# A change to a kernel

A Trainium2 kernel in Tile for eight cores. Each change is traced through the code before it is run; then its result is given, and at the end why.

## The inputs

From the reference program:

~~~python
D_MODEL = 1024
BATCH = 1
SEQ = 512
DEPTH = 1
HEAD_DIM = 64
MIX_WIDTH = D_MODEL
GROUP_WIDTH = MIX_WIDTH // 4
CONV_WIDTH = 3
POOL_WINDOWS = (2, 4, 8, 16)
POOL_GROUP = GROUP_WIDTH // len(POOL_WINDOWS)
DSA_HEADS = GROUP_WIDTH // HEAD_DIM
IDX_HEADS = 8
IDX_DIM = 64
DSA_TOPK_MAX = 256
MOBA_HEADS = GROUP_WIDTH // HEAD_DIM
MOBA_BLOCK = 256
MOBA_TOPB_MAX = 3
REL_BUCKETS = 32
REL_MAX_DIST = 128
N_ATTN_HEADS = DSA_HEADS + MOBA_HEADS
D_FF = -(-8 * D_MODEL // (3 * 256)) * 256
PLE_DIM = 256
Q_BLOCK = 128
MOBA_Q_BLOCK = 64
RMS_EPS = 1e-6
SPLIT_SIZES = (GROUP_WIDTH, GROUP_WIDTH, GROUP_WIDTH,
               GROUP_WIDTH,
               GROUP_WIDTH, GROUP_WIDTH, GROUP_WIDTH, IDX_HEADS * IDX_DIM, IDX_DIM, IDX_HEADS,
               GROUP_WIDTH, GROUP_WIDTH, GROUP_WIDTH)
IN_COLS = sum(SPLIT_SIZES)
kernel_name = "hybrid_conv_pool_dsa_moba_trunk"
_drawn_inputs = setup_float32
def setup_float32(seed: int = 0) -> dict:
    key = jax.random.key(0)
    ks = jax.random.split(key, 20)
    f32 = jnp.float32
    def nrm(k, shape, scale):
        return jax.random.normal(k, shape, f32) * scale
    def gain(k, shape):
        return 1.0 + 0.05 * jax.random.normal(k, shape, f32)
    return {
        "x": nrm(ks[0], (BATCH, SEQ, D_MODEL), 1.0),
        "p": nrm(ks[1], (DEPTH, BATCH, SEQ, PLE_DIM), 1.0),
        "rel_bias": nrm(ks[2], (N_ATTN_HEADS, REL_BUCKETS), 0.5),
        "g_mix_pre": gain(ks[3], (DEPTH, D_MODEL)),
        "w_in": nrm(ks[4], (DEPTH, D_MODEL, IN_COLS), D_MODEL ** -0.5),
        "conv_w": nrm(ks[5], (DEPTH, CONV_WIDTH, GROUP_WIDTH), CONV_WIDTH ** -0.5),
        "pool_w": nrm(ks[6], (DEPTH, len(POOL_WINDOWS), POOL_GROUP, POOL_GROUP), POOL_GROUP ** -0.5),
        "pool_scale": gain(ks[7], (DEPTH, GROUP_WIDTH)),
        "w_out": nrm(ks[8], (DEPTH, MIX_WIDTH, D_MODEL), MIX_WIDTH ** -0.5),
        "g_mix_post": gain(ks[9], (DEPTH, D_MODEL)),
        "g_ffn_pre": gain(ks[10], (DEPTH, D_MODEL)),
        "w_gate_up": nrm(ks[11], (DEPTH, D_MODEL, 2 * D_FF), D_MODEL ** -0.5),
        "w_down": nrm(ks[12], (DEPTH, D_FF, D_MODEL), D_FF ** -0.5),
        "g_ffn_post": gain(ks[13], (DEPTH, D_MODEL)),
        "g_ple": gain(ks[14], (DEPTH, D_MODEL)),
        "w_ple_gate": nrm(ks[15], (DEPTH, D_MODEL, D_MODEL), D_MODEL ** -0.5),
        "w_ple_proj": nrm(ks[16], (DEPTH, PLE_DIM, D_MODEL), PLE_DIM ** -0.5),
    }
def setup_float32(seed=0):
    import zlib
    import numpy as np
    out = dict(_drawn_inputs(seed))
    spreads = {}
    factors = {'g_ple': 23.858}
    for name, (base, spread) in spreads.items():
        noise = np.random.default_rng([zlib.crc32(name.encode()), seed]).standard_normal(out[name].shape)
        drawn = base * np.exp(spread * noise) if base else spread * noise
        out[name] = __import__('jax').numpy.asarray(drawn.astype(out[name].dtype))
    for name, factor in factors.items():
        out[name] = (out[name] * factor).astype(out[name].dtype)
    return out
def setup_inputs():
    return {k: jnp.asarray(v).astype(jnp.bfloat16) for k, v in setup_float32(0).items()}
~~~

## The kernel

This version passes the check below.

~~~python
import math
import ml_dtypes
import numpy as np
import concourse.bass as bass
from concourse import mybir
from concourse.replica_groups import get_cc_xor_peer_info
F32 = mybir.dt.float32
BF = mybir.dt.bfloat16
I32 = mybir.dt.int32
ALU = mybir.AluOpType
AF = mybir.ActivationFunctionType
AX = mybir.AxisListType.X
GRP = [list(range(8))]
NEG = -1.0e30
EPS = 1e-6
def input_shard_spec():
    return {}
def _bucket(n):
    n = np.maximum(n, 0)
    nf = np.maximum(n, 1).astype(np.float32)
    large = 16 + (np.log(nf / np.float32(16)) / np.float32(math.log(8.0)) * np.float32(16)).astype(np.int32)
    return np.where(n < 16, n, np.minimum(large, 31))
def _consts():
    bf = ml_dtypes.bfloat16
    c = {}
    i = np.arange(1024)
    d = 511 - i
    oh = np.zeros((33, 1024), np.float32)
    oh[_bucket(d), i] = 1.0
    oh[:, d < 0] = 0.0
    oh[32, d < 0] = NEG
    c["oh"] = oh.astype(bf)
    e64 = np.eye(64, dtype=np.float32)
    z = np.zeros((64, 64), np.float32)
    j64 = e64[::-1]
    j2 = np.block([[j64, z], [z, j64]])
    e0 = np.block([[e64, e64], [z, z]])
    e1 = np.block([[z, z], [e64, e64]])
    st = np.concatenate([e64, e64], 0)
    c["mats"] = np.concatenate([j2, e0, e1, st], 1).astype(bf)
    cm = np.zeros((8, 128, 256), np.float32)
    for h in range(2):
        s = 2 * np.arange(256) + h
        for k in range(8):
            t = 64 * k + np.arange(64)
            cm[k, 64 * h:64 * h + 64] = np.where(s[None] <= t[:, None], 1e-30, NEG)
    c["cm"] = cm.reshape(1024, 256).astype(bf)
    ic = np.zeros((8, 128, 2, 64), np.float32)
    for k in range(8):
        t = 64 * k + np.arange(64)
        for g, w in enumerate((2, 4, 8, 16)):
            ic[k, (g % 2) * 64:(g % 2) * 64 + 64, g // 2] = 1.0 / np.minimum(t + 1, w)
    c["ic"] = ic.reshape(1024, 128)
    return c
def kernel(tc, ins, outs):
    nc = tc.nc
    with (
        tc.sbuf_pool(name="sb", bufs=1) as P,
        tc.sbuf_pool(name="wk", bufs=2) as W,
        tc.psum_pool(name="ps", bufs=1) as PS,
        tc.tile_pool(name="dr", bufs=1, space=bass.MemoryType.DRAM) as DR,
        tc.manual_schedule(),
    ):
        _body(tc, nc, ins, outs[0], P, W, PS, DR)
def _body(tc, nc, ins, out, P, W, PS, DR):
    consts = {k: nc.inline_tensor(v, name="k_" + k) for k, v in _consts().items()}
    V, S, G, T = nc.vector, nc.scalar, nc.gpsimd, nc.tensor
    x, w_in = ins["x"][0], ins["w_in"][0]
    def bank(i, name, dt=F32):
        return PS.tile([128, 512 if dt == F32 else 1024], dt, name=name, tag=f"b{i}")
    def sb(name, shape, dt=BF, tag=None):
        return P.tile(shape, dt, name=name, tag=tag or name)
    def after(dma, inst):
        tc.add_manual_dep(dma.ins, inst.ins.name,
                          mybir.DependencyInfo(mybir.DependencyClass.Sync, mybir.DependencyReason.DATA),
                          reason="hold the load back")
    gpr = sb("gpr", [8, 128])
    S.dma_start(out=gpr[:], in_=ins["g_mix_pre"][0].rearrange("(k p) -> k p", p=128))
    relb = sb("relb", [8, 32])
    S.dma_start(out=relb[:], in_=ins["rel_bias"][:, :])
    oh = sb("oh", [33, 1024])
    S.dma_start(out=oh[:], in_=consts["oh"][:, :])
    S.preload_act_table_set("natural_log_exp_and_others")
    wkd = w_in.rearrange("(k p) f -> p k f", p=128)
    xa = sb("xa", [128, 4, 1024], tag="big0")
    for j in range(4):
        nc.sync.dma_start(out=xa[:, j, :], in_=x[128 * j:128 * j + 128, :])
    wik = sb("wik", [128, 8, 72])
    nc.sync.dma_start(out=wik[:], in_=wkd[:, :, 2304:2376])
    wiq = sb("wiq", [128, 8, 512], tag="big1")
    for q in range(4):
        nc.sync.dma_start(out=wiq[:, 2 * q:2 * q + 2], in_=wkd[:, 2 * q:2 * q + 2, 1792:2304])
    pid = nc.sync.partition_id()
    cm = sb("cm", [128, 256])
    nc.sync.dma_start(out=cm[:], in_=consts["cm"][bass.ds(pid * 128, 128), :])
    ones = sb("ones", [128, 128])
    G.memset(ones[:], 1.0)
    idt = sb("idt", [128, 128])
    G.affine_select(out=idt[:], in_=ones[:], pattern=[[-1, 128]], compare_op=ALU.is_equal, fill=0.0, base=0,
                    channel_multiplier=1)
    ident = idt[:]
    onesf = sb("onesf", [128, 128], F32)
    G.memset(onesf[:], 32.0)
    nhalf = sb("nhalf", [128, 1], F32)
    G.memset(nhalf[:], -0.5)
    qs = sb("qs", [128, 1], F32)
    G.memset(qs[:], 1.0)
    G.memset(qs[0:64], 0.125)
    zwin = sb("zwin", [128, 8, 80])
    G.memset(zwin[:, 0, 0:16], 0.0)
    eps = sb("eps", [128, 1], F32)
    G.memset(eps[:], EPS)
    ext = sb("ext", [128, 129], F32)
    G.memset(ext[:, 0:1], 3.0e38)
    bext = sb("bext", [128, 129], F32)
    G.memset(bext[:, 0:1], 3.0e38)
    relT = sb("relT", [33, 8])
    G.memset(relT[32:33, :], 1.0)
    blk = sb("blk", [128, 128])
    G.memset(blk[:], 0.0)
    for h in range(2):
        G.memset(blk[64 * h:64 * h + 64, 64 * h:64 * h + 64], 1.0)
    code = sb("code", [128, 256], I32)
    for h in range(2):
        G.iota(code[64 * h:64 * h + 64, :], pattern=[[-2, 256]], base=511 - h, channel_multiplier=0)
    def warm(i, n):
        w = bank(i, "warm")
        for _ in range(n):
            T.matmul(w[:, 0:128], lhsT=ones[:], rhs=ones[:], start=True, stop=True)
    tpid = T.partition_id()
    own = bass.ds(tpid * 64, 64)
    warm(7, 18)
    pg = bank(4, "pg", BF)
    T.transpose(pg[:, 0:8], gpr[:], ident[0:8, 0:8])
    gp = sb("gp", [128, 8], F32)
    V.tensor_copy(out=gp[:], in_=pg[:, 0:8])
    prl = bank(6, "prl", BF)
    T.transpose(prl[0:32, 0:8], relb[:], ident[0:8, 0:8])
    S.copy(out=relT[0:32, :], in_=prl[0:32, 0:8])
    ss = sb("ss", [128, 4], F32)
    rs = sb("rs", [128, 4], F32)
    rsx = sb("rsx", [128, 4], F32)
    junk = sb("junk", [128, 1024])
    junk2 = sb("junk2", [128, 1024])
    xg = sb("xg", [128, 8, 512])
    pik = bank(5, "pik")
    PXB = ((0, 0, 0, 0, 1, 1, 2, 2), (3, 3, 3, 3, 4, 4, 7, 7))
    PXO = (0, 1, 2, 3, 0, 1, 0, 1)
    px = {}
    def sumsq(j, eng):
        if eng is V:
            V.scalar_tensor_tensor(out=junk2[:], in0=xa[:, j, :], scalar=1.0, in1=xa[:, j, :], op0=ALU.mult,
                                   op1=ALU.mult, accum_out=ss[:, j:j + 1])
        else:
            S.activation(out=junk[:], in_=xa[:, j, :], func=AF.Square, accum_out=ss[:, j:j + 1])
        G.tensor_scalar(out=ss[:, j:j + 1], in0=ss[:, j:j + 1], scalar1=1024 * EPS, scalar2=None, op0=ALU.add)
        G.tensor_tensor(out=rs[:, j:j + 1], in0=ss[:, j:j + 1], in1=nhalf[:], op=ALU.pow)
        G.tensor_scalar(out=rsx[:, j:j + 1], in0=rs[:, j:j + 1], scalar1=32.0, scalar2=None, op0=ALU.mult)
    def pxs(h, k):
        b = PXB[h][k]
        if b not in px:
            px[b] = bank(b, f"pxt{b}", BF)
        return px[b], 256 * PXO[k]
    def turn(j):
        for k in range(8):
            t, o = pxs(j // 2, k)
            o += 128 * (j % 2)
            T.transpose(t[:, o:o + 128], xa[:, j, 128 * k:128 * k + 128], ident)
    def evac(h):
        for k in range(8):
            t, o = pxs(h, k)
            src, o = t[:, o:o + 256], xg[:, k, 256 * h:256 * h + 256]
            if k < 6:
                V.tensor_scalar(out=o, in0=src, scalar1=gp[:, k:k + 1], scalar2=None, op0=ALU.mult)
            else:
                S.activation(out=o, in_=src, func=AF.Identity, scale=gp[:, k:k + 1])
    def ikmm(h):
        sl = slice(256 * h, 256 * h + 256)
        for k in range(8):
            T.matmul(pik[0:64, sl], lhsT=wik[:, k, 0:64], rhs=xg[:, k, sl], start=k == 0, stop=k == 7,
                     skip_group_check=True)
    def rbc(j):
        dg = sb(f"dg{j}", [128, 128], F32)
        V.tensor_scalar(out=dg[:], in0=ident, scalar1=rs[:, j:j + 1], scalar2=None, op0=ALU.mult)
        T.matmul(prs[:, 128 * j:128 * j + 128], lhsT=onesf[:], rhs=dg[:], start=True, stop=True)
    turn(0)
    sumsq(0, V)
    turn(1)
    sumsq(1, S)
    sumsq(2, S)
    pb = bank(6, "pb")
    for h in range(2):
        T.matmul(pb[64 * h:64 * h + 8, :], lhsT=relT[:], rhs=oh[:, 512 * h:512 * h + 512], start=True, stop=True)
    evac(0)
    turn(2)
    turn(3)
    ikmm(0)
    sumsq(3, S)
    evac(1)
    piw, piq = bank(1, "piw"), bank(2, "piq")
    def ikk(ks):
        for k in ks:
            T.matmul(pik[0:64, 256:512], lhsT=wik[:, k, 0:64], rhs=xg[:, k, 256:512], start=k == 0, stop=k == 7,
                     skip_group_check=True)
        for k in ks:
            T.matmul(piw[0:64, 0:8], lhsT=xg[:, k, own], rhs=wik[:, k, 64:72], start=k == 0, stop=k == 7)
    def iqk(k):
        for m in range(4):
            T.matmul(piq[:, 64 * m:64 * m + 64], lhsT=wiq[:, k, 128 * m:128 * m + 128], rhs=xg[:, k, own],
                     start=k == 0 and m == 0, stop=k == 7, skip_group_check=True)
    ikk(range(8))
    ikf = sb("ikf", [64, 512], F32)
    S.copy(out=ikf[:], in_=pik[0:64, :])
    bvs = sb("bvs", [8, 1024])
    for h in range(2):
        S.copy(out=bvs[:, 512 * h:512 * h + 512], in_=pb[64 * h:64 * h + 8, :])
    iw = sb("iw", [128, 8], F32)
    S.copy(out=iw[0:64], in_=piw[0:64, 0:8])
    S.copy(out=iw[64:128], in_=piw[0:64, 0:8])
    prs = bank(0, "prs")
    for j in range(4):
        rbc(j)
    for k in range(8):
        iqk(k)
    ik = sb("ik", [64, 512])
    V.tensor_tensor(out=ik[:].rearrange("p (h i) -> p i h", h=2), in0=ikf[:].rearrange("p (i h) -> p i h", h=2),
                    in1=prs[0:64].rearrange("p (i h) -> p i h", h=2), op=ALU.mult)
    rB = sb("rB", [128, 512], F32)
    S.copy(out=rB[:], in_=prs[:])
    warm(6, 6)
    iq = [sb(f"iq{h}", [64, 4, 64]) for h in range(2)]
    S.copy(out=iq[0][:].rearrange("p m f -> p (m f)"), in_=piq[0:64, 0:256])
    V.tensor_copy(out=iq[1][:].rearrange("p m f -> p (m f)"), in_=piq[64:128, 0:256])
    D = sb("D", [128, 4, 64])
    for h in range(2):
        sl = slice(64 * h, 64 * h + 64)
        G.tensor_tensor(out=D[sl], in0=idt[sl, sl].unsqueeze(1).to_broadcast([64, 4, 64]),
                        in1=iw[sl, h::2].unsqueeze(2).to_broadcast([64, 4, 64]), op=ALU.mult)
    bvd = DR.tile([8, 1024], BF, name="bvd")
    hoff = pid * 64 + (pid >= 4) * 1096
    wqkv = sb("wqkv", [128, 8, 3, 64])
    for j in range(3):
        nc.sync.dma_start(out=wqkv[:, :, j, :], in_=wkd[:, :, bass.ds(hoff + 1024 + 256 * j, 64)])
    wz = sb("wz", [128, 8, 128])
    nc.sync.dma_start(out=wz[:], in_=wkd[:, :, bass.ds(pid * 128, 128)])
    nc.sync.dma_start(out=bvd[:], in_=bvs[:])
    mats = sb("mats", [128, 448])
    nc.sync.dma_start(out=mats[:], in_=consts["mats"][:, :])
    J2, E0, E1, st2 = mats[:, 0:128], mats[:, 128:256], mats[:, 256:384], mats[:, 384:448]
    xo = sb("xo", [64, 1024])
    nc.sync.dma_start(out=xo[:], in_=x[bass.ds(pid * 64, 64), :])
    ic = sb("ic", [128, 2, 64], F32)
    nc.sync.dma_start(out=ic[:].rearrange("p a b -> p (a b)"), in_=consts["ic"][bass.ds(pid * 128, 128), :])
    pown = sb("pown", [64, 256])
    nc.sync.dma_start(out=pown[:], in_=ins["p"][0, 0, bass.ds(pid * 64, 64), :])
    wpp = sb("wpp", [128, 2, 1024])
    nc.sync.dma_start(out=wpp[:], in_=ins["w_ple_proj"][0].rearrange("(k p) f -> p k f", p=128))
    wo = sb("wo", [128, 8, 1024])
    wod = ins["w_out"][0].rearrange("(k p) f -> p k f", p=128)
    vecs = sb("vecs", [40, 128])
    for n, g in enumerate(("g_mix_post", "g_ffn_pre", "g_ffn_post", "g_ple")):
        nc.sync.dma_start(out=vecs[8 * n:8 * n + 8], in_=ins[g][0].rearrange("(k p) -> k p", p=128))
    nc.sync.dma_start(out=vecs[32:34], in_=ins["pool_scale"][0].rearrange("(k p) -> k p", p=128))
    nc.sync.dma_start(out=vecs[34:40], in_=ins["conv_w"][0].rearrange("w (k p) -> (w k) p", p=128))
    hb = sb("hb", [128, 4, 512])
    bap = bvd[:]
    for h in range(2):
        nc.sync.dma_start(out=hb[64 * h:64 * h + 64],
                          in_=bass.AP(bap.tensor, bap.offset + h * 1024 + 448 - pid * 64,
                                      [[1, 64], [2048, 4], [1, 512]]))
    pw = sb("pw", [128, 2, 64])
    for h in range(2):
        nc.sync.dma_start(out=pw[64 * h:64 * h + 64], in_=ins["pool_w"][0].rearrange("(j g) c d -> g c j d", g=2)[h])
    psc = bank(0, "psc")
    T.matmul(psc[:, 0:256], lhsT=ident, rhs=cm[:], start=True, stop=False, skip_group_check=True)
    rls = []
    for m in range(4):
        rl = sb(f"rl{m}", [128, 512])
        for n, (i, a, b) in enumerate((((3, 0, 512),), ((4, 0, 512),), ((7, 0, 512),), ((6, 0, 256), (1, 256, 512)))[m]):
            pl = bank(i, "pl")
            for h in range(2):
                T.matmul(pl[64 * h:64 * h + 64, 0:b - a], lhsT=iq[h][:, m, :], rhs=ik[:, a:b], start=True, stop=True)
            if (m + n) % 2:
                V.tensor_scalar(out=rl[:, a:b], in0=pl[:, 0:b - a], scalar1=0.0, scalar2=None, op0=ALU.max)
            else:
                S.activation(out=rl[:, a:b], in_=pl[:, 0:b - a], func=AF.Relu)
        rls.append(rl)
    pqk = bank(5, "pqk")
    def qkmm(ks):
        for k in ks:
            T.matmul(pqk[:], lhsT=wqkv[:, k, 0:2, :], rhs=xg[:, k, :], start=k == 0, stop=k == 7)
    qkmm(range(0, 1))
    for m in range(4):
        for h in range(2):
            T.matmul(psc[64 * h:64 * h + 64, 0:256], lhsT=D[:, m, :], rhs=rls[m][:, 256 * h:256 * h + 256],
                     start=False, stop=m == 3, skip_group_check=True)
    sc = sb("sc", [128, 256], F32)
    V.scalar_tensor_tensor(out=sc[:].bitcast(I32), in0=psc[:, 0:256].bitcast(I32), scalar=-512, in1=code[:],
                           op0=ALU.bitwise_and, op1=ALU.bitwise_or)
    wrk = sb("wrk", [128, 256], F32)
    bq = sb("bq", [128, 1], F32)
    def topk(rounds, replace=True):
        for r in rounds:
            cur = sc if r == 0 else wrk
            V.max(out=ext[:, 1 + 8 * r:9 + 8 * r], in_=cur[:])
            if replace:
                V.match_replace(out=wrk[:], in_to_replace=ext[:, 1 + 8 * r:9 + 8 * r], in_values=cur[:],
                                imm_value=-3.0e38)
    kall = sb("kall", [64, 8, 512])
    qall = sb("qall", [64, 8, 64])
    vall = sb("vall", [128, 8, 4, 64])
    zr = sb("zr", [128, 8, 80])
    with tc.collective(replica_groups=GRP, shared_outs=[qall[:], kall[:], vall[:], zr[:]], sems=4) as cc:
        qkmm(range(1, 8))
        topk(range(0, 2))
        qk = sb("qk", [128, 512])
        V.scalar_tensor_tensor(out=qk[:], in0=pqk[:], scalar=qs[:], in1=rB[:], op0=ALU.mult, op1=ALU.mult)
        cc.remote_dma_broadcast_einops(kall[:], qk[64:128, :], remote_sem=cc.sems[0], repeat="R p f -> S p R f")
        cc.remote_dma_broadcast_einops(qall[:], qk[0:64, :].rearrange("p (s f) -> p s f", s=8),
                                       remote_sem=cc.sems[1], rearrange="R p S f -> S p R f")
        pv = bank(3, "pv")
        for j in range(4):
            for k in range(8):
                T.matmul(pv[:, 64 * j:64 * j + 64], lhsT=xg[:, k, 128 * j:128 * j + 128], rhs=wqkv[:, k, 2, :],
                         start=k == 0, stop=k == 7)
        vv = sb("vv", [128, 4, 64])
        for j in range(4):
            S.activation(out=vv[:, j], in_=pv[:, 64 * j:64 * j + 64], func=AF.Identity, scale=rsx[:, j:j + 1])
        cc.remote_dma_broadcast_einops(vall[:], vv[:], remote_sem=cc.sems[2], repeat="R p j f -> S p R j f")
        pz = bank(2, "pz")
        for k in range(8):
            T.matmul(pz[:], lhsT=wz[:, k, :], rhs=xg[:, k, :], start=k == 0, stop=k == 7)
        zf = sb("zf", [128, 512], F32)
        S.copy(out=zf[:], in_=pz[:])
        G.tensor_tensor(out=zwin[:, :, 16:80], in0=zf[:].rearrange("p (s f) -> p s f", s=8),
                        in1=rB[:].rearrange("p (s f) -> p s f", s=8), op=ALU.mult)
        zev = G.tensor_copy(out=zwin[:, 1:8, 0:16], in_=zwin[:, 0:7, 64:80])
        cc.remote_dma_broadcast_einops(zr[:], zwin[:], remote_sem=cc.sems[3], rearrange="R p S f -> S p R f")
        cc.wait_inc(cc.sems[0], 16, acquire=[kall[:]])
        cc.wait_inc(cc.sems[1], 16, acquire=[qall[:]])
        cc.wait_inc(cc.sems[2], 16, acquire=[vall[:]])
        cc.wait_inc(cc.sems[3], 16, acquire=[zr[:]])
    for q in (3, 1, 0, 2):
        d = nc.sync.dma_start(out=wo[:, 2 * q:2 * q + 2], in_=wod[:, 2 * q:2 * q + 2])
        if q == 3:
            after(d, zev)
    wgu = sb("wgu", [128, 2, 8, 352])
    gud = ins["w_gate_up"][0].rearrange("(k p) f -> p k f", p=128)
    for q in range(2):
        for h in range(2):
            nc.sync.dma_start(out=wgu[:, h, 4 * q:4 * q + 4],
                              in_=gud[:, 4 * q:4 * q + 4, bass.ds(pid * 352 + 2816 * h, 352)])
    wdn = sb("wdn", [128, 3, 1024])
    wdd = ins["w_down"][0]
    nc.sync.dma_start(out=wdn[:, 0:2], in_=wdd[bass.ds(pid * 352, 256), :].rearrange("(k p) f -> p k f", p=128))
    nc.sync.dma_start(out=wdn[0:96, 2], in_=wdd[bass.ds(pid * 352 + 256, 96), :])
    ppo = bank(3, "ppo", BF)
    for k in range(2):
        T.transpose(ppo[:, 64 * k:64 * k + 64], pown[:, 128 * k:128 * k + 128], ident[0:64, 0:64])
    poT = sb("poT", [128, 2, 64])
    S.copy(out=poT[:].rearrange("p k f -> p (k f)"), in_=ppo[:, 0:128])
    ppw = bank(2, "ppw")
    for k in range(2):
        for h in range(2):
            T.matmul(ppw[64 * h:64 * h + 64, :], lhsT=poT[:, k, :], rhs=wpp[:, k, 512 * h:512 * h + 512],
                     start=k == 0, stop=k == 1, skip_group_check=True)
    pwh = sb("pwh", [128, 512])
    pvc = bank(1, "pvc", BF)
    T.transpose(pvc[:, 0:40], vecs[:], ident[0:40, 0:40])
    gv = sb("gv", [128, 40], F32)
    S.copy(out=gv[:], in_=pvc[:, 0:40])
    pxo2 = bank(3, "pxo2", BF)
    for k in range(8):
        T.transpose(pxo2[:, 64 * k:64 * k + 64], xo[:, 128 * k:128 * k + 128], ident[0:64, 0:64])
    xoT = sb("xoT", [128, 8, 64])
    S.copy(out=xoT[:], in_=pxo2[:, 0:512].rearrange("p (k f) -> p k f", k=8))
    S.mul(out=pwh[:], in_=ppw[:], mul=0.5)
    def gB(n, a=0, b=8):
        return gv[:, 8 * n + a:8 * n + b].unsqueeze(2).to_broadcast([128, b - a, 64])
    yT = sb("yT", [128, 8, 64])
    def logits(a, p, last):
        T.matmul(a[:], lhsT=J2, rhs=hb[:, p, :], start=True, stop=False, skip_group_check=True)
        for h in range(2):
            T.matmul(a[64 * h:64 * h + 64, :], lhsT=qall[:, 2 * p + h, :], rhs=kall[:, 2 * p + h, :],
                     start=False, stop=last, skip_group_check=True)
        return a
    st = {}
    def soft1(p, a):
        mx = W.tile([128, 1], F32, name="mx")
        V.tensor_reduce(out=mx[:], in_=a[:], axis=AX, op=ALU.max, negate=True)
        pr = W.tile([128, 512], BF, name="pr")
        sm = W.tile([128, 1], F32, name="sm")
        S.activation(out=pr[:], in_=a[:], func=AF.Exp, bias=mx[:], accum_out=sm[:])
        st[p] = pr, sm
    def av1(p, i):
        pt = bank(i, "pt", BF)
        for t in range(4):
            T.transpose(pt[:, 128 * t:128 * t + 128], st[p][0][:, 128 * t:128 * t + 128], ident)
        st[p] += (pt,)
    def cp(p, eng=None):
        ptb = W.tile([128, 4, 2, 64], BF, name="ptb")
        o = ptb[:].rearrange("p a b c -> p (a b c)")
        pt = st[p][3]
        if eng is V:
            V.tensor_copy(out=o, in_=pt[:, 0:512])
        else:
            S.copy(out=o, in_=pt[:, 0:512])
        st[p] += (ptb,)
    def inv_v(p):
        rc = W.tile([128, 1], F32, name="rc")
        V.reciprocal(out=rc[:], in_=st[p][1][:])
        sr = W.tile([128, 64], BF, name="sr")
        V.tensor_scalar(out=sr[:], in0=st2, scalar1=rc[:], scalar2=None, op0=ALU.mult)
        st[p] += (sr,)
    def inv_p(p, i):
        pc = bank(i, "pc")
        T.matmul(pc[:, 0:64], lhsT=blk[:], rhs=st[p][2][:], start=True, stop=True)
        rcb = W.tile([128, 64], F32, name="rcb")
        S.copy(out=rcb[:], in_=pc[:, 0:64])
        st[p] += (rcb,)
    def av2(p, i):
        ptb, rcb = st[p][4:]
        po = bank(i, "po")
        for t in range(4):
            for h in range(2):
                T.matmul(po[64 * h:64 * h + 64, 0:64], lhsT=vall[:, 2 * p + h, t, :], rhs=ptb[:, t, h, :],
                         start=t == 0, stop=t == 3, skip_group_check=True)
        V.tensor_tensor(out=yT[:, 4 + p, :], in0=po[:, 0:64], in1=rcb[:], op=ALU.mult)
    zh = sb("zh", [128, 2, 80], F32)
    G.tensor_tensor(out=zh[:], in0=zr[:, 2:4, :], in1=zr[:, 0:2, :], op=ALU.mult)
    s2 = sb("s2", [128, 2, 80], F32)
    G.tensor_tensor(out=s2[:, :, 1:80], in0=zr[:, 6:8, 1:80], in1=zr[:, 6:8, 0:79], op=ALU.add)
    s4 = sb("s4", [128, 2, 80], F32)
    G.tensor_tensor(out=s4[:, :, 3:80], in0=s2[:, :, 3:80], in1=s2[:, :, 1:78], op=ALU.add)
    s8 = sb("s8", [128, 80], F32)
    G.tensor_tensor(out=s8[:, 7:80], in0=s4[:, 1, 7:80], in1=s4[:, 1, 3:76], op=ALU.add)
    s16 = sb("s16", [128, 80], F32)
    G.tensor_tensor(out=s16[:, 15:80], in0=s8[:, 15:80], in1=s8[:, 7:72], op=ALU.add)
    pd = sb("pd", [128, 2, 64], F32)
    for g, s in enumerate((s2[:, 0, :], s4[:, 0, :], s8[:], s16[:])):
        sl = slice(64 * (g % 2), 64 * (g % 2) + 64)
        G.tensor_tensor(out=pd[sl, g // 2, :], in0=s[sl, 16:80], in1=ic[sl, g // 2, :], op=ALU.mult)
    pdb = sb("pdb", [128, 2, 64])
    G.tensor_tensor(out=pdb[:], in0=pd[:], in1=zr[:, 6:8, 16:80], op=ALU.subtract)
    xog = sb("xog", [128, 8, 64])
    G.tensor_tensor(out=xog[:], in0=xoT[:], in1=gB(1), op=ALU.mult)
    gg = sb("gg", [128, 16], F32)
    G.tensor_tensor(out=gg[:, 0:8], in0=gv[:, 0:8], in1=gv[:, 8:16], op=ALU.mult)
    G.tensor_tensor(out=gg[:, 8:16], in0=gv[:, 16:24], in1=gv[:, 24:32], op=ALU.mult)
    ct = sb("ct", [128, 2, 64], F32)
    def conv(k):
        for w in range(3):
            i, g = zh[:, k, 14 + w:78 + w], gv[:, 34 + 2 * w + k:35 + 2 * w + k]
            if w:
                V.scalar_tensor_tensor(out=ct[:, k], in0=i, scalar=g, in1=ct[:, k], op0=ALU.mult, op1=ALU.add)
            else:
                V.tensor_scalar(out=ct[:, k], in0=i, scalar1=g, scalar2=None, op0=ALU.mult)
        V.tensor_tensor(out=yT[:, k, :], in0=ct[:, k], in1=zr[:, 4 + k, 16:80], op=ALU.mult)
    warm(6, 8)
    a2 = logits(bank(4, "att"), 2, True)
    a3 = logits(bank(1, "att"), 3, True)
    att = [logits(bank(5, "att"), 0, False), logits(bank(6, "att"), 1, False)]
    topk(range(2, 7))
    V.tensor_copy(out=bq[0:64], in_=ext[64:128, 41:42])
    V.tensor_copy(out=bq[64:128], in_=ext[0:64, 41:42])
    soft1(2, a2)
    topk([7])
    soft1(3, a3)
    topk([8, 9])
    topk([10], False)
    flag = sb("flag", [128, 1])
    V.tensor_tensor(out=flag[:], in0=ext[:, 88:89], in1=bq[:], op=ALU.is_gt)
    ls, rc, dg, pt = {}, {}, {}, {}
    for p in (2, 3):
        ls[p] = W.tile([128, 1], F32, name="ls")
        S.activation(out=ls[p][:], in_=st[p][1][:], func=AF.Ln)
    for p in (2, 3):
        rc[p] = W.tile([128, 1], F32, name="rcm")
        S.activation(out=rc[p][:], in_=ls[p][:], func=AF.Exp, scale=-1.0)
    for p in (2, 3):
        dg[p] = W.tile([128, 128], BF, name="dgm")
        S.activation(out=dg[p][:], in_=ident, func=AF.Identity, scale=rc[p][:])
    warm(3, 24)
    cnt = sb("cnt", [1, 1], I32)
    pfl = bank(3, "pfl")
    T.matmul(pfl[0:1, 0:1], lhsT=flag[:], rhs=ones[:, 0:1], start=True, stop=True)
    S.copy(out=cnt[:], in_=pfl[0:1, 0:1])
    for p in (2, 3):
        pt[p] = bank(4 if p == 2 else 1, "pt")
        for t in range(4):
            T.matmul(pt[p][:, 128 * t:128 * t + 128], lhsT=st[p][0][:, 128 * t:128 * t + 128], rhs=dg[p][:], start=True,
                     stop=True)
        ptb = W.tile([128, 4, 2, 64], BF, name="ptb")
        S.copy(out=ptb[:].rearrange("p a b c -> p (a b c)"), in_=pt[p][:])
        st[p] += (ptb,)
    pmx = bank(7, "pmx")
    def wout(kt, start, stop):
        for m in range(8):
            T.matmul(pmx[:, 64 * m:64 * m + 64], lhsT=wo[:, kt, 128 * m:128 * m + 128], rhs=yT[:, kt, :],
                     start=start and m == 0, stop=stop, skip_group_check=True)
    thr = sb("thr", [128, 1], F32)
    mneg = sb("mneg", [128, 256])
    def merge(lo):
        n = 129 - 2 * lo
        V.tensor_copy(out=bext[0:64, max(lo, 1):lo + n], in_=ext[64:128, max(lo, 1):lo + n])
        V.tensor_copy(out=bext[64:128, max(lo, 1):lo + n], in_=ext[0:64, max(lo, 1):lo + n])
        mn = W.tile([128, 129], F32, name="mn")
        bx = bext[:]
        V.tensor_tensor(out=mn[:, 0:n], in0=ext[:, lo:lo + n],
                        in1=bass.AP(bx.tensor, bx.offset + 128 - lo, [list(bx.ap[0]), [-1, n]]), op=ALU.min)
        V.tensor_reduce(out=thr[:], in_=mn[:, 0:n], axis=AX, op=ALU.max)
        V.tensor_scalar(out=mneg[:], in0=sc[:], scalar1=thr[:], scalar2=NEG, op0=ALU.is_lt, op1=ALU.mult)
        for p in (0, 1):
            T.matmul(att[p][:, 0::2], lhsT=E0, rhs=mneg[:], start=False, stop=True, skip_group_check=True)
            T.matmul(att[p][:, 1::2], lhsT=E1, rhs=mneg[:], start=False, stop=True, skip_group_check=True)
    merge(40)
    conv(0)
    more = nc.values_load(cnt[:], engines=[mybir.EngineType.DVE, mybir.EngineType.PE], min_val=0, max_val=128,
                          skip_runtime_bounds_check_because="a count of flags on 128 partitions")
    with tc.If(more > 0):
        for r in range(10, 15):
            V.match_replace(out=wrk[:], in_to_replace=ext[:, 1 + 8 * r:9 + 8 * r], in_values=wrk[:], imm_value=-3.0e38)
            V.max(out=ext[:, 9 + 8 * r:17 + 8 * r], in_=wrk[:])
        for p in (0, 1):
            logits(att[p], p, False)
        merge(0)
    soft1(0, att[0])
    soft1(1, att[1])
    for p in (2, 3):
        po = bank(4 if p == 2 else 1, "po")
        for t in range(4):
            for h in range(2):
                T.matmul(po[64 * h:64 * h + 64, 0:64], lhsT=vall[:, 2 * p + h, t, :], rhs=st[p][2][:, t, h, :],
                         start=t == 0, stop=t == 3, skip_group_check=True)
        V.tensor_copy(out=yT[:, 4 + p, :], in_=po[:, 0:64])
    pp = bank(3, "pp")
    for j in range(2):
        for h in range(2):
            sl = slice(64 * h, 64 * h + 64)
            T.matmul(pp[sl, 64 * j:64 * j + 64], lhsT=pw[sl, j, :], rhs=pdb[sl, j, :], start=True, stop=True)
    for j in range(2):
        V.tensor_scalar(out=yT[:, 2 + j, :], in0=pp[:, 64 * j:64 * j + 64], scalar1=gv[:, 32 + j:33 + j], scalar2=None,
                        op0=ALU.mult)
    def ggB(n):
        return gg[:, 8 * n:8 * n + 8].unsqueeze(2).to_broadcast([128, 8, 64])
    inv_v(0)
    av1(0, 0)
    cp(0, V)
    wout(6, True, False)
    inv_v(1)
    av1(1, 1)
    cp(1)
    conv(1)
    inv_p(0, 2)
    wout(7, False, False)
    av2(0, 0)
    inv_p(1, 4)
    for kt in (2, 3):
        wout(kt, False, False)
    av2(1, 1)
    for kt in (0, 1):
        wout(kt, False, False)
    wout(4, False, False)
    wout(5, False, True)
    def rstd_mm(sq, i):
        pn = bank(i, "pn")
        for m in range(8):
            T.matmul(pn[:, 0:64], lhsT=ones[:], rhs=sq[:, m, :], start=m == 0, stop=m == 7)
        return pn
    def rstd_fin(pn, name):
        ln = W.tile([128, 64], F32, name="ln")
        S.activation(out=ln[:], in_=pn[:, 0:64], func=AF.Ln, scale=1.0 / 1024, bias=eps[:])
        rb = sb(name, [128, 64])
        S.activation(out=rb[:], in_=ln[:], func=AF.Exp, scale=-0.5)
        return rb[:].unsqueeze(1).to_broadcast([128, 8, 64])
    wC = sb("wC", [128, 8, 128])
    G.tensor_copy(out=wC[:, :, 0:96], in_=wgu[:, 0, :, 256:352])
    G.tensor_copy(out=wC[:, :, 96:128], in_=wgu[:, 1, :, 320:352])
    CH = ((0, 2), (2, 8))
    x1g = [sb(f"x1g{i}", [128, b - a, 64]) for i, (a, b) in enumerate(CH)]
    hall = [sb(f"hall{i}", [128, 8, b - a, 64]) for i, (a, b) in enumerate(CH)]
    hr = sb("hr", [128, 8, 64])
    with tc.collective(replica_groups=GRP, shared_outs=[h[:] for h in hall] + [hr[:]], sems=3) as cc:
        mix = pmx[:].rearrange("p (m f) -> p m f", m=8)
        sq = sb("sq1", [128, 8, 64])
        for h in range(2):
            S.activation(out=sq[:, 4 * h:4 * h + 4], in_=mix[:, 4 * h:4 * h + 4], func=AF.Square)
        rb = rstd_fin(rstd_mm(sq, 2), "r1")
        u = sb("u1", [128, 8, 64])
        V.tensor_tensor(out=u[:], in0=mix, in1=ggB(0), op=ALU.mult)
        warm(3, 30)
        for i, (a, b) in enumerate(CH):
            V.tensor_tensor(out=u[:, a:b], in0=u[:, a:b], in1=rb[:, a:b], op=ALU.mult)
            V.tensor_tensor(out=x1g[i][:], in0=u[:, a:b], in1=xog[:, a:b], op=ALU.add)
            cc.remote_dma_broadcast_einops(hall[i][:], x1g[i][:], remote_sem=cc.sems[i], repeat="R p k f -> S p R k f")
        t1 = sb("t1a", [128, 8, 64])
        V.tensor_tensor(out=t1[:], in0=mix, in1=gB(0), op=ALU.mult)
        V.tensor_tensor(out=t1[:], in0=t1[:], in1=rb, op=ALU.mult)
        x1 = sb("x1", [128, 8, 64])
        V.tensor_tensor(out=x1[:], in0=t1[:], in1=xoT[:], op=ALU.add)
        sq = sb("sq2", [128, 8, 64])
        S.activation(out=sq[:], in_=x1[:], func=AF.Square)
        cc.wait_inc(cc.sems[0], 16, acquire=[hall[0][:]])
        hid = sb("hid", [128, 3, 512])
        NM = (128, 128, 96)
        pC, pD = bank(0, "pC"), bank(1, "pD")
        pgu = [(bank(2 * m + 2, f"pgt{m}"), bank(2 * m + 3, f"put{m}")) for m in range(2)]
        def rest(i):
            a, b = CH[i]
            for k in range(a, b):
                T.matmul(pC[:], lhsT=wC[:, k, :], rhs=hall[i][:, :, k - a, :], start=k == 0, stop=k == 7,
                         skip_group_check=True)
            for k in range(a, b):
                for h in range(2):
                    T.matmul(pD[64 * h:64 * h + 64, 0:256], lhsT=wgu[:, 1, k, 256:320],
                             rhs=hall[i][:, 4 * h:4 * h + 4, k - a, :], start=k == 0, stop=k == 7,
                             skip_group_check=True)
        def gateup(m, i):
            a, b = CH[i]
            for h in range(2):
                for k in range(a, b):
                    T.matmul(pgu[m][h][:], lhsT=wgu[:, h, k, 128 * m:128 * m + 128],
                             rhs=hall[i][:, :, k - a, :], start=k == 0, stop=k == 7, skip_group_check=True)
        rest(0)
        gateup(0, 0)
        rb2 = rstd_fin(rstd_mm(sq, 6), "r2")
        S.preload_act_table(AF.Tanh)
        gateup(1, 0)
        cc.remote_dma_broadcast_einops(hr[:], rb2[:, 0], remote_sem=cc.sems[2], repeat="R p f -> S p R f")
        cc.wait_inc(cc.sems[1], 16, acquire=[hall[1][:]])
        cc.wait_inc(cc.sems[2], 16, acquire=[hr[:]])
    rest(1)
    for m in range(2):
        gateup(m, 1)
    hold = None
    hrf = hr[:].rearrange("p r f -> p (r f)")
    for m, n, pg_ in ((2, 96, pC), (0, 128, pgu[0][0]), (1, 128, pgu[1][0])):
        ga = W.tile([128, 512], F32, name="ga")
        V.tensor_tensor(out=ga[0:n], in0=pg_[0:n, :], in1=hrf[0:n], op=ALU.mult)
        th = W.tile([128, 512], BF, name="th")
        t = S.activation(out=th[0:n], in_=ga[0:n], func=AF.Tanh, scale=0.5)
        hold = hold or t
        gr = W.tile([128, 512], BF, name="gr")
        V.tensor_tensor(out=gr[0:n], in0=ga[0:n], in1=hrf[0:n], op=ALU.mult)
        ta = W.tile([128, 512], BF, name="ta")
        V.scalar_tensor_tensor(out=ta[0:n], in0=th[0:n], scalar=1.0, in1=gr[0:n], op0=ALU.add, op1=ALU.mult)
        for r, t, up in (((slice(0, 64), slice(0, 256), pD[0:64, 0:256]), (slice(0, 64), slice(256, 512), pD[64:128, 0:256]),
                          (slice(64, 96), slice(0, 512), pC[96:128, :])) if m == 2 else
                         ((slice(0, 128), slice(0, 512), pgu[m][1][:]),)):
            V.scalar_tensor_tensor(out=hid[r, m, t], in0=ta[r, t], scalar=0.5, in1=up, op0=ALU.mult, op1=ALU.mult)
    x1c = sb("x1c", [128, 8, 64])
    G.tensor_tensor(out=x1c[:], in0=x1[:], in1=gB(3), op=ALU.mult)
    pgd = ins["w_ple_gate"][0].rearrange("(k p) f -> p k f", p=128)
    wpg = [sb(f"wpg{q}", [128, 4, 1024], tag=f"big{q}") for q in range(2)]
    for q in range(4):
        d = nc.sync.dma_start(out=wpg[q // 2][:, 2 * (q % 2):2 * (q % 2) + 2], in_=pgd[:, 2 * q:2 * q + 2])
        if q == 0:
            after(d, hold)
    S.preload_act_table_set("natural_log_exp_and_others")
    MC = ((0, 3), (3, 5), (5, 7), (7, 8))
    fp = [sb(f"fp{c}", [128, 8, b - a, 64]) for c, (a, b) in enumerate(MC)]
    fr = [sb(f"fr{c}", [128, 8, b - a, 64]) for c, (a, b) in enumerate(MC)]
    pfs = [bank(6, "pfsa"), bank(5, "pfsb")]
    with tc.collective(replica_groups=GRP, shared_outs=[f[:] for f in fr], sems=4) as cc:
        pf = {}
        def down(m, kts):
            if m not in pf:
                pf[m] = bank((7, 0, 1, 2, 3, 7, 0, 1)[m], "pf")
            for kt in kts:
                n = NM[kt]
                T.matmul(pf[m][:], lhsT=wdn[0:n, kt, 128 * m:128 * m + 128], rhs=hid[0:n, kt, :], start=kt == 2,
                         stop=kt == 1)
        def fev(m):
            c = [i for i, (a, b) in enumerate(MC) if a <= m < b][0]
            o = fp[c][:, :, m - MC[c][0], :]
            src = pf[m][:].rearrange("p (s f) -> p s f", s=8)
            if m % 2:
                S.copy(out=o, in_=src)
            else:
                V.tensor_copy(out=o, in_=src)
            if m + 1 == MC[c][1]:
                cc.remote_dma_broadcast_einops(fr[c][:], fp[c][:], remote_sem=cc.sems[c],
                                               rearrange="R p S m f -> S p R m f")
        for m in range(5):
            down(m, (2, 0))
        for m in range(5):
            down(m, (1,))
            fev(m)
        for m in range(5, 8):
            down(m, (2, 0, 1))
            fev(m)
        for c, (a, b) in enumerate(MC):
            cc.wait_inc(cc.sems[c], 16, acquire=[fr[c][:]])
    for c, (a, b) in enumerate(MC):
        for r in range(8):
            o = 64 * (a % 5)
            T.matmul(pfs[c // 2][:, o:o + 64 * (b - a)], lhsT=ident, rhs=fr[c][:, r], start=r == 0,
                     stop=r == 7)
    sq = sb("sq4", [128, 8, 64])
    u, t1 = sb("u2", [128, 8, 64]), sb("t1b", [128, 8, 64])
    for p, (a, b) in enumerate(((0, 5), (5, 8))):
        f = pfs[p][:, 0:64 * (b - a)].rearrange("p (m f) -> p m f", f=64)
        S.activation(out=sq[:, a:b], in_=f, func=AF.Square)
        V.tensor_tensor(out=u[:, a:b], in0=f, in1=gg[:, 8 + a:8 + b].unsqueeze(2).to_broadcast([128, b - a, 64]),
                        op=ALU.mult)
        V.tensor_tensor(out=t1[:, a:b], in0=f, in1=gB(2, a, b), op=ALU.mult)
    rb = rstd_fin(rstd_mm(sq, 4), "r3")
    S.preload_act_table(AF.Tanh)
    warm(7, 26)
    V.tensor_tensor(out=t1[:], in0=t1[:], in1=rb, op=ALU.mult)
    V.tensor_tensor(out=u[:], in0=u[:], in1=rb, op=ALU.mult)
    x2 = sb("x2", [128, 8, 64])
    V.tensor_tensor(out=x2[:], in0=t1[:], in1=x1[:], op=ALU.add)
    h3 = sb("h3", [128, 8, 64])
    V.tensor_tensor(out=h3[:], in0=u[:], in1=x1c[:], op=ALU.add)
    sq3 = sb("sq3", [128, 8, 64])
    S.activation(out=sq3[:], in_=x2[:], func=AF.Square)
    pn3 = bank(3, "pn3")
    px2 = bank(4, "px2")
    ms3 = sb("ms3", [128, 1], F32)
    r3 = sb("r3", [128, 1], F32)
    def rows():
        for k in range(8):
            for h in range(2):
                T.matmul(pn3[64 * h:64 * h + 64, 0:1], lhsT=sq3[:, k, :], rhs=ones[:, 0:1], start=k == 0, stop=k == 7,
                         skip_group_check=True)
        V.tensor_scalar(out=ms3[:], in0=pn3[:, 0:1], scalar1=4.0 / 1024, scalar2=4 * EPS, op0=ALU.mult, op1=ALU.add)
        G.tensor_tensor(out=r3[:], in0=ms3[:], in1=nhalf[:], op=ALU.pow)
        for m in range(8):
            h = m // 4
            T.matmul(px2[64 * h:64 * h + 64, 128 * (m % 4):128 * (m % 4) + 128], lhsT=x2[:, m, :], rhs=ident,
                     start=True, stop=True)
    fin = [sb(f"fin{c}", [128, 256]) for c in range(2)]
    fall = [sb(f"fall{c}", [128, 8, 256]) for c in range(2)]
    for c in range(2):
        G.memset(fall[c][:], 0.0)
    od = out[0].rearrange("(r p) (h c f) -> c h p r f", p=64, h=2, c=2)
    with tc.collective(replica_groups=GRP, shared_outs=[f[:] for f in fall], sems=2) as cc:
        for c in range(2):
            sl = slice(256 * c, 256 * c + 256)
            pgl = bank(c, "pgl")
            for k in range(8):
                for h in range(2):
                    T.matmul(pgl[64 * h:64 * h + 64, 0:256], lhsT=h3[:, k, :],
                             rhs=wpg[k // 4][:, k % 4, 512 * h + 256 * c:512 * h + 256 * c + 256],
                             start=k == 0, stop=k == 7, skip_group_check=True)
                if c == 0 and k == 4:
                    rows()
            tg = W.tile([128, 256], BF, name="tg")
            S.activation(out=tg[:], in_=pgl[:, 0:256], func=AF.Tanh, scale=r3[:])
            gpw = W.tile([128, 256], F32, name="gpw")
            V.scalar_tensor_tensor(out=gpw[:], in0=tg[:], scalar=1.0, in1=pwh[:, sl], op0=ALU.add, op1=ALU.mult)
            V.tensor_tensor(out=fin[c][:], in0=gpw[:], in1=px2[:, sl], op=ALU.add)
        nc.sync.dma_start(out=od[0, 0][:, 0], in_=fin[0][0:64])
        nc.sync.dma_start(out=od[0, 1][:, 0], in_=fin[0][64:128])
        for arm in tc.SwitchCoreId([mybir.EngineType.Pool], n=128):
            me = arm.logical % 8
            if me == 0:
                cc.wait_entry_barrier(synchronizes=[f[:] for f in fall])
            for c in range(2):
                if me:
                    to = get_cc_xor_peer_info(arm.logical, me)
                    cc.remote_dma(fall[c][:, me], fin[c][:], remote_sem=cc.sems[c], pid=to.peer_pid,
                                  routing_id=to.peer_routing_id, dma_engine_mask=to.peer_dma_mask)
                else:
                    n = sum(get_cc_xor_peer_info(arm.logical + r, r).peer_dma_mask.bit_count() for r in range(1, 8))
                    cc.wait_inc(cc.sems[c], n, acquire=[fall[c][:]])
    nc.sync.dma_start(out=od[0, 0][:, 1:8], in_=fall[0][0:64, 1:8])
    nc.scalar.dma_start(out=od[0, 1][:, 1:8], in_=fall[0][64:128, 1:8])
    nc.sync.dma_start(out=od[1, 0][:, 1:8], in_=fall[1][0:64, 1:8])
    nc.scalar.dma_start(out=od[1, 1][:, 1:8], in_=fall[1][64:128, 1:8])
    nc.sync.dma_start(out=od[1, 0][:, 0], in_=fin[1][0:64])
    nc.scalar.dma_start(out=od[1, 1][:, 0], in_=fin[1][64:128])
~~~

## The check

Each version is built for the chip and then run in the instruction-level simulator with its race detector on. The run must end, and the outputs must be finite and agree with the reference within bounds. A version can fail by a data race, a semaphore race, a deadlock, NaN or inf, wrong values, a read of memory that it has not written, or a refusal by the build. The simulator fills memory that was never written with NaN and refuses most reads of bytes that still belong to an earlier tile. Tile gives a tile its slot at its first write; tiles of one tag take their slots in the order in which the code first writes them, while other ready work may be reordered; a deadlock over slots is found when the kernel is built.

## Change 1, to the kernel above

~~~diff
--- before.py
+++ after.py
@@ -197,45 +197,47 @@
     ikmm(0)
     sumsq(3, S)
     evac(1)
-    piw, piq = bank(1, "piw"), bank(2, "piq")
-    def ikk(ks):
-        for k in ks:
-            T.matmul(pik[0:64, 256:512], lhsT=wik[:, k, 0:64], rhs=xg[:, k, 256:512], start=k == 0, stop=k == 7,
-                     skip_group_check=True)
-        for k in ks:
-            T.matmul(piw[0:64, 0:8], lhsT=xg[:, k, own], rhs=wik[:, k, 64:72], start=k == 0, stop=k == 7)
-    def iqk(k):
-        for m in range(4):
-            T.matmul(piq[:, 64 * m:64 * m + 64], lhsT=wiq[:, k, 128 * m:128 * m + 128], rhs=xg[:, k, own],
-                     start=k == 0 and m == 0, stop=k == 7, skip_group_check=True)
-    ikk(range(8))
+    piq = [bank(2, "piqa"), bank(1, "piqb")]
+    piw = bank(3, "piw")
+    for k in range(8):
+        T.matmul(pik[0:64, 256:512], lhsT=wik[:, k, 0:64], rhs=xg[:, k, 256:512], start=k == 0, stop=k == 7,
+                 skip_group_check=True)
+    for k in range(8):
+        T.matmul(piw[0:8, 0:64], lhsT=wik[:, k, 64:72], rhs=xg[:, k, own], start=k == 0, stop=k == 7)
     ikf = sb("ikf", [64, 512], F32)
     S.copy(out=ikf[:], in_=pik[0:64, :])
-    bvs = sb("bvs", [8, 1024])
-    for h in range(2):
-        S.copy(out=bvs[:, 512 * h:512 * h + 512], in_=pb[64 * h:64 * h + 8, :])
-    iw = sb("iw", [128, 8], F32)
-    S.copy(out=iw[0:64], in_=piw[0:64, 0:8])
-    S.copy(out=iw[64:128], in_=piw[0:64, 0:8])
+    iwT = sb("iwT", [8, 64])
+    S.copy(out=iwT[:], in_=piw[0:8, 0:64])
     prs = bank(0, "prs")
     for j in range(4):
         rbc(j)
-    for k in range(8):
-        iqk(k)
-    ik = sb("ik", [64, 512])
-    V.tensor_tensor(out=ik[:].rearrange("p (h i) -> p i h", h=2), in0=ikf[:].rearrange("p (i h) -> p i h", h=2),
-                    in1=prs[0:64].rearrange("p (i h) -> p i h", h=2), op=ALU.mult)
-    rB = sb("rB", [128, 512], F32)
-    S.copy(out=rB[:], in_=prs[:])
-    warm(6, 6)
-    iq = [sb(f"iq{h}", [64, 4, 64]) for h in range(2)]
-    S.copy(out=iq[0][:].rearrange("p m f -> p (m f)"), in_=piq[0:64, 0:256])
-    V.tensor_copy(out=iq[1][:].rearrange("p m f -> p (m f)"), in_=piq[64:128, 0:256])
+    bvs = sb("bvs", [8, 1024])
+    S.copy(out=bvs[:, 0:512], in_=pb[0:8, :])
+    pwt = bank(3, "pwt", BF)
+    T.transpose(pwt[0:64, 0:8], iwT[:], ident[0:8, 0:8])
+    iw = sb("iw", [128, 8], F32)
+    S.copy(out=iw[0:64], in_=pwt[0:64, 0:8])
+    S.copy(out=iw[64:128], in_=pwt[0:64, 0:8])
+    S.copy(out=bvs[:, 512:1024], in_=pb[64:72, :])
     D = sb("D", [128, 4, 64])
     for h in range(2):
         sl = slice(64 * h, 64 * h + 64)
         G.tensor_tensor(out=D[sl], in0=idt[sl, sl].unsqueeze(1).to_broadcast([64, 4, 64]),
                         in1=iw[sl, h::2].unsqueeze(2).to_broadcast([64, 4, 64]), op=ALU.mult)
+    for k in range(8):
+        for m in range(4):
+            T.matmul(piq[m // 2][:, 64 * (m % 2):64 * (m % 2) + 64], lhsT=wiq[:, k, 128 * m:128 * m + 128],
+                     rhs=xg[:, k, own], start=k == 0 and m % 2 == 0, stop=k == 7, skip_group_check=True)
+    ik = sb("ik", [64, 512])
+    V.tensor_tensor(out=ik[:].rearrange("p (h i) -> p i h", h=2), in0=ikf[:].rearrange("p (i h) -> p i h", h=2),
+                    in1=prs[0:64].rearrange("p (i h) -> p i h", h=2), op=ALU.mult)
+    iq = [sb(f"iq{h}", [64, 4, 64]) for h in range(2)]
+    for h in range(2):
+        sl = slice(64 * h, 64 * h + 64)
+        S.copy(out=iq[h][:, 0:2].rearrange("p m f -> p (m f)"), in_=piq[0][sl, 0:128])
+        V.tensor_copy(out=iq[h][:, 2:4].rearrange("p m f -> p (m f)"), in_=piq[1][sl, 0:128])
+    rB = sb("rB", [128, 512], F32)
+    S.copy(out=rB[:], in_=prs[:])
     bvd = DR.tile([8, 1024], BF, name="bvd")
     hoff = pid * 64 + (pid >= 4) * 1096
     wqkv = sb("wqkv", [128, 8, 3, 64])
@@ -354,6 +356,15 @@
     wdd = ins["w_down"][0]
     nc.sync.dma_start(out=wdn[:, 0:2], in_=wdd[bass.ds(pid * 352, 256), :].rearrange("(k p) f -> p k f", p=128))
     nc.sync.dma_start(out=wdn[0:96, 2], in_=wdd[bass.ds(pid * 352 + 256, 96), :])
+    def logits(a, p, last):
+        T.matmul(a[:], lhsT=J2, rhs=hb[:, p, :], start=True, stop=False, skip_group_check=True)
+        for h in range(2):
+            T.matmul(a[64 * h:64 * h + 64, :], lhsT=qall[:, 2 * p + h, :], rhs=kall[:, 2 * p + h, :],
+                     start=False, stop=last, skip_group_check=True)
+        return a
+    a2 = logits(bank(4, "att"), 2, True)
+    a3 = logits(bank(1, "att"), 3, True)
+    att = [logits(bank(5, "att"), 0, False), logits(bank(6, "att"), 1, False)]
     ppo = bank(3, "ppo", BF)
     for k in range(2):
         T.transpose(ppo[:, 64 * k:64 * k + 64], pown[:, 128 * k:128 * k + 128], ident[0:64, 0:64])
@@ -374,16 +385,9 @@
         T.transpose(pxo2[:, 64 * k:64 * k + 64], xo[:, 128 * k:128 * k + 128], ident[0:64, 0:64])
     xoT = sb("xoT", [128, 8, 64])
     S.copy(out=xoT[:], in_=pxo2[:, 0:512].rearrange("p (k f) -> p k f", k=8))
-    S.mul(out=pwh[:], in_=ppw[:], mul=0.5)
     def gB(n, a=0, b=8):
         return gv[:, 8 * n + a:8 * n + b].unsqueeze(2).to_broadcast([128, b - a, 64])
     yT = sb("yT", [128, 8, 64])
-    def logits(a, p, last):
-        T.matmul(a[:], lhsT=J2, rhs=hb[:, p, :], start=True, stop=False, skip_group_check=True)
-        for h in range(2):
-            T.matmul(a[64 * h:64 * h + 64, :], lhsT=qall[:, 2 * p + h, :], rhs=kall[:, 2 * p + h, :],
-                     start=False, stop=last, skip_group_check=True)
-        return a
     st = {}
     def soft1(p, a):
         mx = W.tile([128, 1], F32, name="mx")
@@ -456,17 +460,13 @@
             else:
                 V.tensor_scalar(out=ct[:, k], in0=i, scalar1=g, scalar2=None, op0=ALU.mult)
         V.tensor_tensor(out=yT[:, k, :], in0=ct[:, k], in1=zr[:, 4 + k, 16:80], op=ALU.mult)
-    warm(6, 8)
-    a2 = logits(bank(4, "att"), 2, True)
-    a3 = logits(bank(1, "att"), 3, True)
-    att = [logits(bank(5, "att"), 0, False), logits(bank(6, "att"), 1, False)]
-    topk(range(2, 7))
+    topk(range(2, 6))
+    soft1(2, a2)
+    topk([6])
+    soft1(3, a3)
+    topk([7, 8, 9])
     V.tensor_copy(out=bq[0:64], in_=ext[64:128, 41:42])
     V.tensor_copy(out=bq[64:128], in_=ext[0:64, 41:42])
-    soft1(2, a2)
-    topk([7])
-    soft1(3, a3)
-    topk([8, 9])
     topk([10], False)
     flag = sb("flag", [128, 1])
     V.tensor_tensor(out=flag[:], in0=ext[:, 88:89], in1=bq[:], op=ALU.is_gt)
@@ -480,6 +480,7 @@
     for p in (2, 3):
         dg[p] = W.tile([128, 128], BF, name="dgm")
         S.activation(out=dg[p][:], in_=ident, func=AF.Identity, scale=rc[p][:])
+    S.mul(out=pwh[:], in_=ppw[:], mul=0.5)
     warm(3, 24)
     cnt = sb("cnt", [1, 1], I32)
     pfl = bank(3, "pfl")
@@ -514,7 +515,6 @@
             T.matmul(att[p][:, 0::2], lhsT=E0, rhs=mneg[:], start=False, stop=True, skip_group_check=True)
             T.matmul(att[p][:, 1::2], lhsT=E1, rhs=mneg[:], start=False, stop=True, skip_group_check=True)
     merge(40)
-    conv(0)
     more = nc.values_load(cnt[:], engines=[mybir.EngineType.DVE, mybir.EngineType.PE], min_val=0, max_val=128,
                           skip_runtime_bounds_check_because="a count of flags on 128 partitions")
     with tc.If(more > 0):
@@ -538,9 +538,6 @@
         for h in range(2):
             sl = slice(64 * h, 64 * h + 64)
             T.matmul(pp[sl, 64 * j:64 * j + 64], lhsT=pw[sl, j, :], rhs=pdb[sl, j, :], start=True, stop=True)
-    for j in range(2):
-        V.tensor_scalar(out=yT[:, 2 + j, :], in0=pp[:, 64 * j:64 * j + 64], scalar1=gv[:, 32 + j:33 + j], scalar2=None,
-                        op0=ALU.mult)
     def ggB(n):
         return gg[:, 8 * n:8 * n + 8].unsqueeze(2).to_broadcast([128, 8, 64])
     inv_v(0)
@@ -548,16 +545,20 @@
     cp(0, V)
     wout(6, True, False)
     inv_v(1)
+    for j in range(2):
+        V.tensor_scalar(out=yT[:, 2 + j, :], in0=pp[:, 64 * j:64 * j + 64], scalar1=gv[:, 32 + j:33 + j], scalar2=None,
+                        op0=ALU.mult)
     av1(1, 1)
     cp(1)
-    conv(1)
+    conv(0)
     inv_p(0, 2)
-    wout(7, False, False)
     av2(0, 0)
     inv_p(1, 4)
+    wout(7, False, False)
+    av2(1, 1)
+    conv(1)
     for kt in (2, 3):
         wout(kt, False, False)
-    av2(1, 1)
     for kt in (0, 1):
         wout(kt, False, False)
     wout(4, False, False)
~~~

### Trace

1. Hunks in the diff's order.
 - Hunk 1, index front end: `piq` becomes two tiles, on b2 and b1. `piw` moves from b1 to b3 and is computed transposed as [8,64]. New `iwT` [8,64] and `pwt` (b3, bf16) appear. The `bvs`, `iw`, `D`, `iq`, `rB` lines are reordered, and `warm(6, 6)` goes.
 - Hunk 2: `def logits` and the writes of `a2` (b4), `a3` (b1), `att` (b5, b6) go ahead of `ppo`.
 - Hunk 3: the `S.mul` into `pwh` and the old `def logits` leave.
 - Hunk 4: `warm(6, 8)` and the old logits calls leave. The topk rounds are regrouped, and the `bq` copies come after round 9.
 - Hunk 5: `S.mul` into `pwh` now follows the `dgm` activations.
 - Hunks 6 to 8: `conv(0)`, `conv(1)`, the `yT[:, 2 + j]` scaling, `wout(7)` and `av2(1, 1)` change places.

2. Transposed `piw`. `lhsT=wik[:, k, 64:72]` is [128,8] and `rhs=xg[:, k, own]` is [128,64], so the output is `piw[0:8, 0:64]`; k=0 starts, k=7 stops. Before b3 is `pxt3`, whose columns for k=0..3 are read by V in `evac(1)`, earlier in the code. `S.copy(out=iwT[:]...)` fills all 8x64 elements. The transpose with `ident[0:8, 0:8]` gives [64,8] bf16 in `pwt`; its runs are 8 elements, even and unit step. Both `iw` halves are filled from `pwt[0:64, 0:8]`.
   Does bf16 `iwT` lose accuracy? `D` is a bf16 tile holding the identity times `iw`, so the value was rounded to bf16 there before. The stored `D` is the same.

3. Split `piq`. At k=0, m=0 starts b2 and m=1 adds columns 64:128 without start. The start cleared the bits of the whole bank, so m=1 overwrites. m=2 starts b1 and m=3 follows likewise. k=3 accumulates all four, and k=7 stops. `iq[h][:, 0:2]` comes from `piq[0][sl, 0:128]` (m=0,1) and `iq[h][:, 2:4]` from `piq[1]` (m=2,3), so the head map is kept. S reads b2 while V reads b1, which are different banks. `pb[64:72, :]` is still read before `pl` takes b6, and `prs` is read by V and S before `psc` takes b0.

4. Could the front end block? T order is `pik`, `piw`, four `rbc`, `pwt`, `piq`. `pwt` waits for `iwT`, and S has only `ikf` in front of that. `rbc` waits for V's `dg` and G's `rs`, both after `evac(1)` and `sumsq(3, S)`. Every wait points backwards in the code, so nothing circles here.

5. Bank history after the collective. `a2` on b4 follows `pl` of m=1, consumed before it. `att[0]` on b5 follows `pqk`, read into `qk`. `att[1]` on b6 follows `pl` of m=3, first half. `a3` on b1 follows `pl` of m=3, second half, consumed by `rl3`. Those first writes have their slots. `hb`, `qall` and `kall` were written or acquired earlier, so operands are ready.

6. What takes b1 after `a3`? The lines between hunks 2 and 3 are unchanged: old lines 360 to 373 and new lines 371 to 384 are 14 each. They hold `pvc = bank(1, "pvc", BF)` and `T.transpose(pvc[:, 0:40], vecs[:], ident[0:40, 0:40])`. `PS` has `bufs=1`, and both tiles carry tag b1. Before the change `pvc` was written first and `a3` came after `gv` had read it. Now `a3` is first, so the first write of `pvc` needs every access of `a3` to be over.

7. Who ends the accesses of `a3`? Only `soft1(3, a3)`: V's `tensor_reduce` and then `S.activation(out=pr[:], in_=a[:], func=AF.Exp...)`. In the code it stands after `topk([6])`.
   Who waits on `pvc`? `S.copy(out=gv[:], in_=pvc[:, 0:40])`, on S, ahead of that exponential. The chain is: the `pvc` transpose waits for S's exponential on `a3`; the exponential stands behind `S.copy` into `gv` on S; that copy waits for the `pvc` transpose. The cycle is closed with one slot on b1.

8. Could another order break it? `tc.manual_schedule()` wraps the body, so the instructions are taken to be issued per engine in the written order. The PSUM page of the Trainium skill states that the ScalarE queue is strict FIFO, so the copy into `gv` cannot be passed at run time. If the scheduler did put the ready exponentials ahead of the `gv` copy, b1 would go `a3`, `pvc`, `pt[3]` and nothing would circle, since `soft1(3, a3)` needs neither `gv` nor `xoT`. That would contradict the manual schedule, whose builder code is not printed.

9. T alone is stuck as well: behind the `pvc` transpose sit the `pxo2` transposes and `warm(3, 24)`. V can go on through `topk` and the `soft1` reductions, but the release needs S.

10. Remaining places, briefly. `ppw` on b2 is read by the later `S.mul`, before `inv_p(0, 2)` takes b2 for `pc`. `bq` reads `ext[..., 41:42]`, the first value of round 5, and `flag` reads column 88, the last value of round 10; both are written before. `yT[:, 2..3]` is written before `wout(2)` and `wout(3)`. `conv(0)` and `conv(1)` precede `wout(0)` and `wout(1)`. `av2(0, 0)` on b0 follows `cp(0, V)`, and `av2(1, 1)` on b1 follows `cp(1)`. `wout(6)` still starts `pmx` and `wout(5)` still stops it. These moves keep their data in order.

11. Weighing. One fault stands: the b1 slot cycle between `a3`, `pvc`, `gv` and the exponential of `soft1(3, a3)`. It holds on every run when written order is kept, and it comes before any value is compared. The forecast is a deadlock over slots found by the build; the only doubt is a scheduler free to move S's work.

Verdict before the run: it deadlocks (chance of passing: 9 in 100).

### Result

The version deadlocked.

~~~text
concourse.bass_interp.DeadlockException: Deadlock detected!
Tile pvc_553 (needed by I-554, InstMatmult from kernel.py::380) is waiting for a slot of tag 'b1' of pool 'ps' (bufs=1); all of that tag's slots are held by att_530.
If the tiles on a line above must be live at the same time, raise bufs= for their tag or give some of them another tag.
Core 0, ins I-556, InstTensorCopy from kernel.py::382 deadlocked waiting for instruction I-554, InstMatmult from kernel.py::380 to complete in instruction I-556
Core 0, ins I-558, InstMatmult from kernel.py::385 deadlocked waiting for instruction I-554, InstMatmult from kernel.py::380 to start in instruction I-558
Core 0, ins I-559, InstMatmult from kernel.py::385 deadlocked waiting for instruction I-558, InstMatmult from kernel.py::385 to start in instruction I-559
Core 0, ins I-560, InstMatmult from kernel.py::385 deadlocked waiting for instruction I-559, InstMatmult from kernel.py::385 to start in instruction I-560
Core 0, ins I-562, InstMatmult from kernel.py::385 deadlocked waiting for instruction I-560, InstMatmult from kernels/tile
~~~

## Trying a fix

Steps 6 to 8 found it: `pvc_553` (I-554, line 380) wants the b1 slot of `att_530`, which is `a3`; I-556 at 382 is the `gv` copy, and the 385 lines are `pxo2`. The message is cut. Bank 0 is free between `psc` and `av1(0, 0)`.

~~~diff
--- before.py
+++ after.py
@@ -377,5 +377,5 @@
                      start=k == 0, stop=k == 1, skip_group_check=True)
     pwh = sb("pwh", [128, 512])
-    pvc = bank(1, "pvc", BF)
+    pvc = bank(0, "pvc", BF)
     T.transpose(pvc[:, 0:40], vecs[:], ident[0:40, 0:40])
     gv = sb("gv", [128, 40], F32)
~~~

With `pvc` on b0, its write needs only the release of `psc`, read into `sc` before `topk(range(0, 2))`. The copy into `gv` then precedes the `a3` exponential without a circle. The next b0 tile is `pt` of `av1(0, 0)`, long after `gv`. `ppo`, `ppw` and `pxo2` on b3 and b2 wait only backwards, and the later moves recount cleanly. What is left is a hidden race or value fault in the reordered parts. Chance of passing: 88 in 100.

The patched version passed the check.

The run confirms that `pvc` on b0 removes the deadlock and that the reordered parts pass the check; the patched version was not run on a chip. It cures the fault and keeps the whole change. The forecast's "needs only the release of `psc`" is true of the slot; the transpose also needs `vecs` and `ident`. b7 is another place, free between `pl` of m=2 and `pmx`, but no run tested it.

## Why change 1 failed

The deciding rule is one slot per tag with `bufs=1`, given at first write and, within a tag, in code order; it comes from the stated check and the message. In the earlier passing kernel `pvc` took b1 first, and `gv` had read it before `a3` was written, so the release depended on nothing behind the copy.

On a chip. The build stops while the instructions are being ordered, so no program exists and nothing reaches a chip.

The trace in hindsight. Steps 6 and 7 decided it, and they hold. Step 4 is false in one detail: G writes `rs` inside `sumsq`, and `sumsq(3, S)` stands before `evac(1)` in the code, so of the two it names it is V's `dg` that comes after `evac(1)`. Its conclusion, that every wait there points backwards, still holds.

Step 8's doubt, that ready exponentials might be put ahead of the copy, is settled for this build: they were not. That step leaned on builder behaviour which is not printed, and said so. The trace named no second fault, and the pass of the patched version shows none; it also agrees with step 10.

To carry over. When a tile's first write is moved ahead of another tile with the same one-slot tag, check that no engine must finish work on the later tile before it reaches the read that releases the earlier one.
